# A change to a kernel

A Trainium2 kernel in Tile for eight cores. Each change is traced through the code before it is run; then its result is given, and at the end why.

## The inputs

From the reference program:

~~~python
D_MODEL = 1024
BATCH = 1
SEQ = 512
DEPTH = 2
CTX_LEN = 256
GRID_W = 64
SGU_HEADS = 4
SGU_HEAD_DIM = 64
SGU_W = SGU_HEADS * SGU_HEAD_DIM
CHUNK = 128
FNET_GROUPS = 4
FNET_GROUP_DIM = 64
FNET_W = FNET_GROUPS * FNET_GROUP_DIM
MLA_HEADS = 4
QK_NOPE_DIM = 128
QK_ROPE_DIM = 64
QK_DIM = QK_NOPE_DIM + QK_ROPE_DIM
V_DIM = 128
Q_LORA = 256
KV_LORA = 128
MLA_W = MLA_HEADS * V_DIM
Q_BLOCK = 128
ROPE_THETA = 10000.0
OFF_U = 0
OFF_V = OFF_U + SGU_W
OFF_F = OFF_V + SGU_W
OFF_Q = OFF_F + FNET_W
OFF_KV = OFF_Q + Q_LORA
OFF_KR = OFF_KV + KV_LORA
IN_W = OFF_KR + QK_ROPE_DIM
MIX_W = SGU_W + FNET_W + MLA_W
N_EXPERTS = 16
EC_FACTOR = 2
D_EXPERT = 512
EPS = 1e-6
kernel_name = "hybrid_dit_sgu_fnet_mla_ecmoe"
_drawn_inputs = setup_float32
def setup_float32(seed: int = 0) -> dict:
    key = jax.random.key(0)
    ks = jax.random.split(key, 22)
    def nrm(k, shape, scale):
        return jax.random.normal(k, shape, jnp.float32) * scale
    return {
        "x": nrm(ks[0], (BATCH, SEQ, D_MODEL), 1.0),
        "c": nrm(ks[1], (BATCH, D_MODEL), 1.0),
        "ctx": nrm(ks[2], (BATCH, CTX_LEN, D_MODEL), 1.0),
        "c_ctx": nrm(ks[3], (D_MODEL,), 1.0),
        "w_ada": nrm(ks[4], (DEPTH, D_MODEL, 6 * D_MODEL), 0.5 * D_MODEL ** -0.5),
        "b_ada": nrm(ks[5], (DEPTH, 6 * D_MODEL), 0.01),
        "w_in": nrm(ks[6], (DEPTH, D_MODEL, IN_W), D_MODEL ** -0.5),
        "sgu_norm": 1.0 + nrm(ks[7], (DEPTH, SGU_W), 0.01),
        "w_sgu": nrm(ks[8], (DEPTH, SGU_HEADS, CHUNK, CHUNK), CHUNK ** -0.5),
        "b_sgu": 1.0 + nrm(ks[9], (DEPTH, SGU_HEADS, CHUNK), 0.01),
        "q_lora_norm": 1.0 + nrm(ks[10], (DEPTH, Q_LORA), 0.01),
        "w_uq": nrm(ks[11], (DEPTH, Q_LORA, MLA_HEADS * QK_DIM), Q_LORA ** -0.5),
        "kv_lora_norm": 1.0 + nrm(ks[12], (DEPTH, KV_LORA), 0.01),
        "w_ukv": nrm(ks[13], (DEPTH, KV_LORA, MLA_HEADS * (QK_NOPE_DIM + V_DIM)), KV_LORA ** -0.5),
        "q_norm": 1.0 + nrm(ks[14], (DEPTH, QK_DIM), 0.01),
        "k_norm": 1.0 + nrm(ks[15], (DEPTH, QK_DIM), 0.01),
        "w_out": nrm(ks[16], (DEPTH, MIX_W, D_MODEL), MIX_W ** -0.5),
        "w_router": nrm(ks[17], (DEPTH, D_MODEL, N_EXPERTS), D_MODEL ** -0.5),
        "w_gate": nrm(ks[18], (DEPTH, N_EXPERTS, D_MODEL, D_EXPERT), D_MODEL ** -0.5),
        "w_up": nrm(ks[19], (DEPTH, N_EXPERTS, D_MODEL, D_EXPERT), D_MODEL ** -0.5),
        "w_down": nrm(ks[20], (DEPTH, N_EXPERTS, D_EXPERT, D_MODEL), D_EXPERT ** -0.5),
    }
def setup_float32(seed=0):
    import zlib
    import numpy as np
    out = dict(_drawn_inputs(seed))
    spreads = {}
    factors = {'ctx': 4.679,
     'b_ada': 4.495,
     'sgu_norm': 8.0,
     'b_sgu': 8.0,
     'q_lora_norm': 8.0,
     'kv_lora_norm': 8.0,
     'q_norm': 8.0,
     'k_norm': 8.0}
    for name, (base, spread) in spreads.items():
        noise = np.random.default_rng([zlib.crc32(name.encode()), seed]).standard_normal(out[name].shape)
        drawn = base * np.exp(spread * noise) if base else spread * noise
        out[name] = __import__('jax').numpy.asarray(drawn.astype(out[name].dtype))
    for name, factor in factors.items():
        out[name] = (out[name] * factor).astype(out[name].dtype)
    return out
def setup_inputs():
    return {k: jnp.asarray(v).astype(jnp.bfloat16) for k, v in setup_float32(0).items()}
~~~

## The kernel

This version passes the check below. Parts that the changes do not touch are left out, as marked.

~~~python
import numpy as np
import concourse.bass as bass
from concourse import mybir
F32, F16, BF, I32 = mybir.dt.float32, mybir.dt.float16, mybir.dt.bfloat16, mybir.dt.int32
ACT = mybir.ActivationFunctionType
ALU = mybir.AluOpType
AX = mybir.AxisListType
GROUPS = [list(range(8))]
CORES = ("core_a", "core_b", "hbm")
GC = 0.7978845608028654
def input_shard_spec():
    return {
# ... lines 13 to 28 left out
    c5, s5 = dft(512, 512 ** -0.5)
# ... lines 30 to 52 left out
    sel = np.zeros((4, 3, 128))
# ... lines 54 to 71 left out
def kernel(tc, ins, outs):
    nc = tc.nc
    V, S, G, PE = nc.vector, nc.scalar, nc.gpsimd, nc.tensor
# ... lines 75 to 80 left out
    with es:
        cst = es.enter_context(tc.sbuf_pool(name="cst", bufs=1))
        wp = es.enter_context(tc.sbuf_pool(name="wp", bufs=1))
        mp = es.enter_context(tc.sbuf_pool(name="mp", bufs=2))
        st = es.enter_context(tc.sbuf_pool(name="st", bufs=1))
        w2 = es.enter_context(tc.sbuf_pool(name="w2", bufs=2))
        sm = es.enter_context(tc.sbuf_pool(name="sm", bufs=4))
        ps = es.enter_context(tc.psum_pool(name="ps", bufs=8))
        es.enter_context(tc.manual_schedule(engines={mybir.EngineType.PE, mybir.EngineType.SP, mybir.EngineType.Pool}))
        def bank(dt=F32):
            n = 512 if dt == F32 else 1024
            return ps.tile([128, n], dt, name="bank", tag="bank")
        def bc(ap, shape):
            return ap.to_broadcast(shape)
        def pw(out, x, eps, psum=True):
            (V if psum else G).tensor_scalar(out, x, eps, None, ALU.add)
# ... lines 97 to 102 stand in the diff
        id32 = cst.tile([128, 128], F32, name="id32")
        load(id32[:], tabs["id32"][:, :])
# ... lines 105 to 121 stand in the diff
            d["wukv"] = wp.tile([128, 4, 256], BF, name="wukv", tag="wukv")
            if gate is not None:
                G.tensor_copy(d["wukv"][0:1, 0, 0:1], gate)
            load(d["wukv"][:], ins["w_ukv"][l].rearrange("p (h f) -> p h f", h=4))
            d["wuq"] = wp.tile([128, 2, 4, 192], BF, name="wuq", tag="wuq")
            load(d["wuq"][:], ins["w_uq"][l].rearrange("(t p) (h f) -> p t h f", p=128, h=4))
        def load_in(l, part, gate=None):
            d = L[l]
            wv = ins["w_in"][l].rearrange("(t p) f -> p t f", p=128)
            a, z = ((768, 1216), (0, 768))[part]
            w = wp.tile([128, 8, z - a], BF, name="win", tag=f"win{part}")
            d[f"win{part}"] = w
            if gate is not None:
                G.tensor_copy(w[0:1, 0, 0:1], gate)
            load(w[:], wv[:, :, a:z])
        def load_s(l):
            d = L[l]
            d["wsx"] = st.tile([64, 4, 128], BF, name="wsx", tag="wsx")
            load(d["wsx"][:], ins["w_sgu"][l, :, bass.ds((pid % 2) * 64, 64), :].rearrange("h p q -> p h q"))
            if l == 0:
                d["wsc"] = st.tile([32, 4, 128], BF, name="wsc")
                load(d["wsc"][:], ins["w_sgu"][l, :, bass.ds((pid % 4) * 32, 32), :].rearrange("h p q -> p h q"))
        def load_n(l):
            d = L[l]
            d["sgn"] = st.tile([96, 256], BF, name=f"sgn{l}")
            load(d["sgn"][:], ins["sgu_norm"][l].partition_broadcast(96))
            d["bsx"] = st.tile([4, 64], BF, name=f"bsx{l}")
            load(d["bsx"][:], ins["b_sgu"][l, :, bass.ds((pid % 2) * 64, 64)])
            if l == 0:
                d["bsc"] = st.tile([4, 32], BF, name="bsc")
                load(d["bsc"][:], ins["b_sgu"][l, :, bass.ds((pid % 4) * 32, 32)])
        def load_out(l, half, gate=None):
# ... lines 154 to 163 left out
        def load_moe(l, e, which, gate=None):
            d = L[l]
            for w in which:
                nm, src = {"g": ("wg", ins["w_gate"]), "u": ("wu", ins["w_up"]), "d": ("wd", ins["w_down"])}[w]
                a = mp.tile([128, 4, 1024] if w == "d" else [128, 8, 512], BF, name=nm, tag=nm)
                if gate is not None:
                    G.tensor_copy(a[0:1, 0, 0:1], gate)
# ... lines 171 to 177 stand in the diff
        load(vrow[6:8, :], ins["k_norm"][:, 0:128])
        load(vrow[8:10, :], ins["kv_lora_norm"][:, :])
        rrow = cst.tile([4, 64], BF, name="rrow")
        load(rrow[0:2, :], ins["q_norm"][:, 128:192])
# ... lines 182 to 189 stand in the diff
        V.memset(ones[:], 1.0)
        onesd = cst.tile([128, 1], BF, name="onesd")
# ... lines 192 to 199 left out
        qrz = [cst.tile([128, 2, 2, 128], F16, name=f"qrz{i}") for i in range(2)]
        for q in qrz:
            G.memset(q[:], 0.0)
        def stage_s(l):
            d = L[l]
            d["wst"] = st.tile([64, 4, 4, 128], BF, name="wst", tag="part1")
            G.memset(d["wst"][:], 0.0)
            if l == 0:
                d["wsct"] = st.tile([32, 4, 2, 128], BF, name="wsct", tag="vC")
                G.memset(d["wsct"][:], 0.0)
        stage_s(0)
        def gelu2(x, shape, tag):
            a = w2.tile(shape, F32, name="g_a", tag=tag + "a", bufs=1)
            S.activation(a[:], x, ACT.Square, scale=(0.044715 * GC) ** 0.5)
            V.scalar_tensor_tensor(a[:], a[:], GC, x, ALU.add, ALU.mult)
            S.activation(a[:], a[:], ACT.Tanh)
            V.scalar_tensor_tensor(a[:], a[:], 1.0, x, ALU.add, ALU.mult)
            return a
        def warm(n):
            b = bank()
            for _ in range(n):
                PE.matmul(b[:].rearrange("p (a f) -> p a f", a=4), id16[:], id16[:].unsqueeze(1).to_broadcast([128, 4, 128]), start=True, stop=True)
# ... lines 222 to 242 left out
        def modulate(xv, rb, mod, part, nt, lo, xn=None):
# ... lines 244 to 274 left out
        id_bf = cst.tile([128, 128], BF, name="id_bf")
# ... lines 276 to 282 stand in the diff
        PE.transpose(cb[:, 0:16], csil[:], id32[0:16, 0:16])
        chl = cst.tile([128, 8, 2, 2], F16, name="chl")
        cv = cb[:, 0:16].rearrange("p (t d) -> p d t", t=2)
        V.tensor_scalar(chl[:, :, 0, :], cv, 0.5, None, ALU.mult)
# ... lines 287 to 293 stand in the diff
            S.copy(bcol[:], bb[:, 0:6])
# ... lines 295 to 304 left out
        def ada_recv(cc, sem, mod, mine):
            inc = cc.remote_dma_broadcast_einops(mod[:].rearrange("p (r i) t -> p r (i t)", r=8), mine[:].rearrange("p i t -> p (i t)"),
                                                 remote_sem=sem, repeat="R p f -> S p R f")
            cc.wait_inc(sem, inc, acquire=[mod[:]])
# ... lines 309 to 322 left out
        with tc.collective(replica_groups=GROUPS, shared_outs=[mod[:]], sems=1) as cc:
            ada_recv(cc, cc.sems[0], mod, mine0)
# ... lines 325 to 327 left out
        sel = cst.tile([4, 384], F16, name="sel")
# ... lines 329 to 336 left out
        load(iota[:], tabs["iota"][:, :])
# ... lines 338 to 346 stand in the diff
            sv = rrow[:].rearrange("p (b s i) -> p b s i", b=2, s=2)
# ... lines 348 to 353 left out
        vcol = cst.tile([128, 20], F32, name="vcol")
# ... lines 355 to 358 left out
            rt = d["rt"] = st.tile([128, 4, 96], F32, name=f"rt{l}", tag="rt")
# ... lines 360 to 370 left out
        def prep_qr(l, eng):
            d = L[l]
            wqr = d["wqr"] = wp.tile([128, 2, 2, 256], BF, name="wqr", tag="wqr")
            for kt in range(2):
                qs = d["wuq"][:, kt, :, 128:192]
                eng.tensor_copy(wqr[:, kt, 0, :].rearrange("p (h f) -> p h f", h=4), qs)
                dv = wqr[:, kt, 1, :].rearrange("p (h b s i) -> p h b s i", h=4, b=2, s=2)
                sv = qs.rearrange("p h (b s i) -> p h b s i", b=2, s=2)
                for s in range(2):
                    eng.tensor_copy(dv[:, :, :, s, :], sv[:, :, :, 1 - s, :])
        def prep_u(l):
            d = L[l]
            wukT = d["wukT"] = wp.tile([128, 4, 128], BF, name="wukT", tag="wukT")
            b = bank(BF)
            for h in range(4):
                PE.transpose(b[:, h * 128:(h + 1) * 128], d["wukv"][:, h, 0:128], id_bf[:])
            S.copy(wukT[:].rearrange("p h f -> p (h f)"), b[:, 0:512])
        def prep_n(l):
            d = L[l]
            bs = d["bs"] = st.tile([4, 96], F16, name=f"bs{l}")
            S.copy(bs[:, 0:64], d["bsx"][:])
            if l == 0:
                S.copy(bs[:, 64:96], d["bsc"][:])
# ... lines 394 to 418 left out
        def ag_rows(cc, sem, dst, src, p0, p1, j):
            inc = cc.remote_dma_broadcast_einops(dst[:], src[p0:p1, :].rearrange_multi_partition("(p j) f -> p j f", j=j),
                                                 remote_sem=sem, repeat="R p j f -> S (R p) j f")
            cc.wait_inc(sem, inc, acquire=[dst[:]])
        for l in range(2):
            last = l == 1
            d = L[l]
            TQ = 64 if last else 96
# ... lines 427 to 431 left out
            if l == 0:
# ... lines 433 to 438 stand in the diff
            aT = st.tile([128, 8, 384], F16, name="aT", tag="rx8")
            aK = st.tile([4, 8, 192], F16, name="aK", tag="aK")
            kX = st.tile([128, 4, 128], F16, name="kX", tag="kX")
            kC = st.tile([128, 2, 128], F16, name="kC", tag="kC")
            vX = st.tile([128, 4, 512], F16, name="vX", tag="rx4")
            vC = st.tile([128, 2, 512], F16, name="vC", tag="vC")
            win1 = d["win1"]
            bvf, bu = bank(), bank()
            sets = [(0, 64)] + ([] if last else [(64, 32)])
            QA, QR, RQ = [], qrz, []
# ... lines 449 to 454 stand in the diff
                    for dt in range(8):
# ... lines 456 to 462 stand in the diff
            ckp = w2.tile([128, 96], F32, name="ckp", tag="ckp", bufs=1)
# ... lines 464 to 469 left out
            kr = w2.tile([128, 2, 96], F32, name="kr", tag="kr", bufs=1)
# ... lines 471 to 474 left out
            bks = bank()
# ... lines 476 to 517 stand in the diff
                for qx in (qh, ql):
# ... lines 519 to 521 left out
            for o in range(2):
                for hp in range(2):
                    k = 0
                    for qx in (qh, ql):
                        for kt in range(2):
                            c0 = (o * 2 + hp) * 96
                            PE.matmul(bqr[:, c0:c0 + TQ], d["wqr"][:, kt, o, hp * 128:(hp + 1) * 128], qx[:, kt, 0:TQ], start=k == 0, stop=k == 3)
# ... lines 529 to 544 stand in the diff
            ra = w2.tile([128, 2, 96], F32, name="ra", tag="ra", bufs=1)
            rb_ = w2.tile([128, 2, 96], F32, name="rbq", tag="rbq", bufs=1)
# ... lines 547 to 554 stand in the diff
            vf(range(0, 4))
            bqa = bank()
            for h in range(4):
                PE.matmul(bqa[:, h * 96:h * 96 + TQ], d["wukT"][:, h, :], nh[:, h, 0:TQ], start=True, stop=False)
# ... lines 559 to 585 stand in the diff
                for b_ in range(nb):
                    PE.matmul(brq[:, b_:b_ + 1], sqn[:, b_ * hpb:(b_ + 1) * hpb, :].rearrange("p h n -> p (h n)"), ones[:], start=True, stop=True)
                    for hq in range(hpb):
                        h = b_ * hpb + hq
                        rows = slice((h % 2) * 64, (h % 2) * 64 + 64)
                        o = brh[hq * n:(hq + 1) * n, b_:b_ + 1]
# ... lines 592 to 676 stand in the diff
                    A, nj, wt = (vX, 4, d["wsT"]) if si == 0 else (vC, 2, d.get("wcT"))
# ... lines 678 to 695 left out
            def fft2(ft):
                bf2 = bank()
                for c0, n, o in [(0, 64, 0)] + ([] if last else [(64, 32, 128)]):
# ... lines 699 to 731 stand in the diff
                tmp2 = w2.tile([128, 8, 96], F32, name="tmp", tag="xn", bufs=1)
                for hb in range(2):
# ... lines 734 to 740 left out
                    for t, c0, c1 in conds(TQ):
                        g = mod[:, 16 + hb * 4:20 + hb * 4, t:t + 1].to_broadcast([128, 4, c1 - c0])
                        V.tensor_tensor(tmp[:, :, c0:c1], pv[:, :, c0:c1], g, ALU.mult)
                    eng = G if half == 0 else V
                    eng.tensor_tensor(x1[:, hb * 4:hb * 4 + 4, 0:TQ], tmp[:, :, 0:TQ], base[:, hb * 4:hb * 4 + 4, 0:TQ], ALU.add)
            if l == 0:
                stage_s(1)
            out_part(0, xT)
            for si, (c0, n) in enumerate(sets):
                bo = bank()
                keys = ([kX[:, j, :] for j in range(4)] if si == 0 else []) + [kC[:, j, :] for j in range(2)]
# ... lines 752 to 766 left out
            cc_ = tc.collective(replica_groups=GROUPS, shared_outs=souts, sems=4)
# ... lines 768 to 784 left out
            hs_ = st.tile([96, 1024], F16, name="hs", tag="hs")
            S.copy(hs_[0:TQ, 0:512], bh[0:TQ, 0:512])
            V.tensor_copy(hs_[0:TQ, 512:1024], bh[0:TQ, 512:1024])
            s0, s1, s2, s3 = cc.sems
            for sem, dst, src, p0, p1, j in [(s0, gX, aff, 0, 64, 4), (s1, gC, aff, 64, 96, 2), (s2, hX, hs_, 0, 64, 4), (s3, hC, hs_, 64, 96, 2)]:
                if not (last and p0 == 64):
# ... lines 791 to 798 stand in the diff
            for gt, nj, cap, nmx in jobs:
# ... lines 800 to 803 left out
                rows = []
                for e in (1, 0):
                    br = bank()
                    for j in range(nj):
# ... lines 808 to 817 stand in the diff
                s_ = st.tile([128, nj, 2, cap], F16, name="ssel" + nmx, tag="tokv" if nmx == "x" else "sselc")
# ... lines 819 to 830 left out
                G.tensor_scalar(oh[:], own[:], 0.5, None, ALU.mult)
# ... lines 832 to 841 stand in the diff
                bx = bank()
# ... lines 843 to 866 left out
            for e in range(2):
# ... lines 868 to 875 left out
                V.scalar_tensor_tensor(th[:, 0:4 * E], th[:, 0:4 * E], 1.0, bg[:, 0:4 * E], ALU.add, ALU.mult)
# ... lines 877 to 882 stand in the diff
                    for ft in range(4):
                        PE.matmul(by[0:E, :], hid[e][:, ft, 0:E], d[f"wd{e}"][:, ft, nb * 512:(nb + 1) * 512], start=ft == 0, stop=ft == 3)
                    (S.copy if e == 0 else V.tensor_copy)(yx[e * 64:e * 64 + 64, nb * 512:(nb + 1) * 512], by[0:64, :])
                    if not last:
                        (V.tensor_copy if e == 0 else S.copy)(yc[e * 32:e * 32 + 32, nb * 512:(nb + 1) * 512], by[64:96, :])
# ... lines 888 to 893 stand in the diff
                ada_recv(cch, cch.sems[2], mod1, mine1)
                ada_fix(mod1)
            for hb in range(2):
                part = st.tile([128, 8, 4, TQ], F16, name="part", tag="rx8" if hb == 0 else "part1")
# ... lines 898 to 914 left out
                inc = cch.remote_dma_broadcast_einops(rec[hb][:], part[:].rearrange("p s d n -> p s (d n)"), remote_sem=cch.sems[hb],
                                                      rearrange="R p S f -> S p R f")
                cch.wait_inc(cch.sems[hb], inc, acquire=[rec[hb][:]])
            cc.__exit__(None, None, None)
            if not last:
                load_out(1, 0, part[0:1, 0, 3, 0:1])
                load_out(1, 1)
                load_moe(1, 0, "g")
# ... lines 923 to 928 stand in the diff
                xv = [b_[:, 0:4 * TQ].rearrange("p (d n) -> p d n", d=4) for b_ in bs2]
# ... lines 930 to 941 left out
        cc = tc.collective(replica_groups=GROUPS, shared_outs=[f[:] for f in fin], sems=2)
        cch = cc.__enter__()
        for hb in range(2):
# ... lines 945 to 951 left out
            inc = cch.remote_dma_broadcast_einops(fin[hb][:], fo[:], remote_sem=cch.sems[hb], repeat="R p f -> S p R f")
            cch.wait_inc(cch.sems[hb], inc, acquire=[fin[hb][:]])
# ... lines 954 to 956 left out
~~~

## The check

Each version is built for the chip and then run in the instruction-level simulator with its race detector on. The run must end, and the outputs must be finite and agree with the reference within bounds. A version can fail by a data race, a semaphore race, a deadlock, NaN or inf, wrong values, a read of memory that it has not written, or a refusal by the build. The simulator fills memory that was never written with NaN and refuses most reads of bytes that still belong to an earlier tile. Tile gives a tile its slot at its first write; tiles of one tag take their slots in the order in which the code first writes them, while other ready work may be reordered; a deadlock over slots is found when the kernel is built.

## Change 1, to the kernel above

~~~diff
--- before.py
+++ after.py
@@ -97,6 +97,20 @@
             G.tensor_tensor(out, out, mhalf[0:out.shape[0], 0:out.shape[1]], ALU.pow)
         def load(dst, src):
             nc.sync.dma_start(dst, src)
+        wada, brow = [None, None], [None, None]
+        def load_ada(l, part, gate=None):
+            wv = ins["w_ada"][l].rearrange("(t p) f -> p t f", p=128)
+            if part == 0:
+                wada[l] = []
+            w = wp.tile([128, 8, 384], BF, name="wada", tag=f"wada{part}")
+            if gate is not None:
+                G.tensor_copy(w[0:1, 0, 0:1], gate)
+            load(w[:], wv[:, :, part * 384:(part + 1) * 384])
+            wada[l].append(w)
+            if part == 0:
+                brow[l] = st.tile([6, 128], BF, name=f"brow{l}")
+                load(brow[l][:], ins["b_ada"][l].rearrange("(t p) -> t p", p=128))
+        load_ada(0, 0)
         crow = cst.tile([16, 128], BF, name="crow")
         load(crow[0:8, :], ins["c"][0, :].rearrange("(t p) -> t p", p=128))
         load(crow[8:16, :], ins["c_ctx"][:].rearrange("(t p) -> t p", p=128))
@@ -105,17 +119,7 @@
         xtok = st.tile([96, 1024], BF, name="xtok", tag="hs")
         load(xtok[0:64, :], ins["x"][0, :, :])
         load(xtok[64:96, :], ins["ctx"][0, :, :])
-        wada, brow = [None, None], [None, None]
-        def load_ada(l):
-            wv = ins["w_ada"][l].rearrange("(t p) f -> p t f", p=128)
-            wada[l] = []
-            brow[l] = st.tile([6, 128], BF, name=f"brow{l}")
-            load(brow[l][:], ins["b_ada"][l].rearrange("(t p) -> t p", p=128))
-            for h in range(2):
-                w = wp.tile([128, 8, 384], BF, name="wada", tag=f"wada{h}")
-                load(w[:], wv[:, :, h * 384:(h + 1) * 384])
-                wada[l].append(w)
-        load_ada(0)
+        load_ada(0, 1)
         L = [dict(), dict()]
         def load_u(l, gate=None):
             d = L[l]
@@ -171,7 +175,9 @@
                     gate = None
                 load(a[:], src[l, e].rearrange("(t p) f -> p t f", p=128))
                 d[nm + str(e)] = a
+        load_s(0)
         load_in(0, 0)
+        load_u(0)
         vrow = cst.tile([10, 128], BF, name="vrow")
         load(vrow[0:4, :], ins["q_lora_norm"].rearrange("l (t p) -> (l t) p", p=128))
         load(vrow[4:6, :], ins["q_norm"][:, 0:128])
@@ -182,8 +188,6 @@
         load(rrow[2:4, :], ins["k_norm"][:, 128:192])
         rope = cst.tile([128, 192], F32, name="rope")
         load(rope[:], tabs["rope"][bass.ds(pid, 1), :, :].rearrange("o p f -> (o p) f"))
-        load_u(0)
-        load_s(0)
         mhalf = cst.tile([128, 4], F32, name="mhalf")
         G.memset(mhalf[:], -0.5)
         ones = cst.tile([128, 1], BF, name="ones")
@@ -276,7 +280,7 @@
         V.tensor_copy(id_bf[:], id32[:])
         id16 = cst.tile([128, 128], F16, name="id16")
         V.tensor_copy(id16[:], id32[:])
-        csil = cst.tile([16, 128], F32, name="csil")
+        csil = w2.tile([16, 128], F32, name="csil", tag="sqn64", bufs=1)
         S.activation(csil[:], crow[:], ACT.Tanh, scale=0.5)
         V.scalar_tensor_tensor(csil[:], csil[:], 1.0, crow[:], ALU.add, ALU.mult)
         cb = bank()
@@ -287,7 +291,7 @@
         V.scalar_tensor_tensor(chl[:, :, 1, :], cv, 0.5, chl[:, :, 0, :], ALU.mult, ALU.subtract)
         def ada_mine(l):
             bb = bank()
-            brf = sm.tile([6, 128], F32, name="brf", tag="brf", bufs=1)
+            brf = w2.tile([6, 128], F32, name="brf", tag="gu64a", bufs=1)
             S.copy(brf[:], brow[l][:])
             PE.transpose(bb[:, 0:6], brf[:], id32[0:6, 0:6])
             bcol = sm.tile([128, 6], F32, name="bcol", tag="bcol")
@@ -338,9 +342,9 @@
         load_r(0)
         load_r(1)
         load_out(0, 0)
-        vrf = cst.tile([10, 128], F32, name="vrf")
+        vrf = w2.tile([10, 128], F32, name="vrf", tag="ol256", bufs=1)
         S.copy(vrf[:], vrow[:])
-        rrf = cst.tile([4, 2, 128], F32, name="rrf")
+        rrf = w2.tile([4, 2, 128], F32, name="rrf", tag="junk", bufs=1)
         S.copy(rrf[:, 0, :].rearrange("p (g f) -> p g f", g=2), rrow[:].unsqueeze(1).to_broadcast([4, 2, 64]))
         for g in range(2):
             dv = rrf[:, 1, g * 64:(g + 1) * 64].rearrange("p (b s i) -> p b s i", b=2, s=2)
@@ -433,6 +437,7 @@
                 prep_qr(0, G)
                 prep_n(0)
             win0, rt = d["win0"], d["rt"]
+            warm(7)
             tokk = st.tile([96, 128], F16, name="tokk", tag="tokk")
             rkm = st.tile([4, 2, 96], F16, name="rkm", tag="rkm")
             tokv = st.tile([96, 512], F16, name="tokv", tag="tokv")
@@ -449,6 +454,8 @@
             cc_ = tc.collective(replica_groups=GROUPS, shared_outs=[aT[:], aK[:], kX[:], kC[:], vX[:]] + ([] if last else [vC[:]]), sems=6)
             cc = cc_.__enter__()
             s0, s1, s2, s3, s4, s5 = cc.sems
+            ms = tc.manual_schedule(engines={mybir.EngineType.DVE, mybir.EngineType.Activation})
+            ms.__enter__()
             bkv, bkr, bq = bank(), [bank(), bank()], [bank(), bank()]
             def proj(o, w, n):
                 for i, hx in enumerate((hh, hl)):
@@ -456,7 +463,6 @@
                         PE.matmul(o, w(dt), hx[:, dt, 0:n], start=dt == 0 and i == 0, stop=dt == 7 and i == 1)
             def proj_q(kt):
                 proj(bq[kt][:, 0:TQ], lambda dt: win0[:, dt, kt * 128:128 + kt * 128], TQ)
-            warm(7)
             proj(bkv[:, 0:96], lambda dt: win0[:, dt, 256:384], 96)
             sqk = w2.tile([128, 96], F32, name="sqk", tag="sqk", bufs=1)
             S.activation(sqk[:], bkv[:, 0:96], ACT.Square)
@@ -476,42 +482,45 @@
             PE.transpose(bks[:, 0:96], bc(rkc0[:], [96, 128]), id32[0:96, 0:96])
             msgT = st.tile([128, 4, 96], F16, name="msgT", tag="msgT")
             ck = w2.tile([128, 96], F32, name="ck", tag="ck", bufs=1)
+            V.tensor_tensor(kr[:, 1, :], bkr[1][:, 0:96], rt[:, 3, :], ALU.mult)
             V.tensor_tensor(ck[:], ckp[:], bks[:, 0:96], ALU.mult)
+            V.tensor_tensor(kr[:, 0, :], kr[:, 0, :], kr[:, 1, :], ALU.add)
             V.tensor_copy(msgT[:, 0, :], ck[:])
-            V.tensor_tensor(kr[:, 1, :], bkr[1][:, 0:96], rt[:, 3, :], ALU.mult)
+            S.copy(msgT[:, 2, :], kr[:, 0, :])
             V.tensor_tensor(msgT[:, 1, :], ck[:], msgT[:, 0, :], ALU.subtract)
-            V.tensor_tensor(kr[:, 0, :], kr[:, 0, :], kr[:, 1, :], ALU.add)
-            V.tensor_copy(msgT[:, 2, :], kr[:, 0, :])
             V.tensor_tensor(msgT[:, 3, :], kr[:, 0, :], msgT[:, 2, :], ALU.subtract)
             proj_q(0)
+            i0 = cc.remote_dma_broadcast_einops(aT[:], msgT[:].rearrange("p a n -> p (a n)"), remote_sem=s0, repeat="R p f -> S p R f")
+            cc.wait_inc(s0, i0, acquire=[aT[:]])
             qh = w2.tile([128, 2, 96], F16, name="qh", tag="qh", bufs=1)
             ql = w2.tile([128, 2, 96], F16, name="ql", tag="ql", bufs=1)
             sqp = w2.tile([128, 2, 96], BF, name="sqp", tag="sqp", bufs=1)
-            i0 = cc.remote_dma_broadcast_einops(aT[:], msgT[:].rearrange("p a n -> p (a n)"), remote_sem=s0, repeat="R p f -> S p R f")
-            cc.wait_inc(s0, i0, acquire=[aT[:]])
+            def q_split(kt):
+                col = vcol[:, l * 2 + kt:l * 2 + kt + 1]
+                S.activation(qh[:, kt, 0:TQ], bq[kt][:, 0:TQ], ACT.Copy, scale=col)
+                V.scalar_tensor_tensor(ql[:, kt, 0:TQ], bq[kt][:, 0:TQ], col, qh[:, kt, 0:TQ], ALU.mult, ALU.subtract)
             bkn = bank()
             for h in range(4):
                 PE.matmul(bkn[:, h * 96:(h + 1) * 96], d["wukv"][:, h, 0:128], msgT[:, 0, :], start=True, stop=True)
             btk = bank(F16)
             PE.transpose(btk[0:96, 0:128], msgT[:, 0, :], id16[:])
             proj_q(1)
+            q_split(0)
             sqn_ = w2.tile([128, 4, 96], F32, name="sqkn", tag="sqkn", bufs=1)
             S.activation(sqn_[:].rearrange("p h n -> p (h n)"), bkn[:, 0:384], ACT.Square, scale=192 ** -0.5)
             V.tensor_copy(tokk[:], btk[0:96, 0:128])
+            q_split(1)
             ag_rows(cc, s1, kX, tokk, 0, 64, 4)
             ag_rows(cc, s2, kC, tokk, 64, 96, 2)
             if l == 0:
                 load_out(0, 1, tokk[0:1, 0:1])
-            for kt in range(2):
-                col = vcol[:, l * 2 + kt:l * 2 + kt + 1]
-                S.activation(qh[:, kt, 0:TQ], bq[kt][:, 0:TQ], ACT.Copy, scale=col)
-                V.scalar_tensor_tensor(ql[:, kt, 0:TQ], bq[kt][:, 0:TQ], col, qh[:, kt, 0:TQ], ALU.mult, ALU.subtract)
             brk = bank()
             for h in range(4):
                 PE.matmul(brk[0:96, 0:4], sqn_[:, h, :], oneh[:, h, :], start=h == 0, stop=False)
             PE.matmul(brk[0:96, 0:4], sqr_[0:64, :], oneh[0:64, 4, :], start=False, stop=True)
             rkc = sm.tile([96, 4], F32, name="rkc", tag="rkc", bufs=1)
-            pw(rkc[:], brk[0:96, 0:4], 1e-6)
+            S.copy(rkc[:], brk[0:96, 0:4])
+            pw(rkc[:], rkc[:], 1e-6, False)
             bqn, bqr = bank(), bank()
             for h in range(4):
                 k = 0
@@ -529,16 +538,10 @@
                             k += 1
             brf_ = bank()
             PE.transpose(brf_[0:4, 0:96], rkc[:], id32[0:96, 0:96])
-            V.tensor_copy(rkm[:, 0, :], brf_[0:4, 0:96])
-            V.tensor_tensor(rkm[:, 1, :], brf_[0:4, 0:96], rkm[:, 0, :], ALU.subtract)
-            i3 = cc.remote_dma_broadcast_einops(aK[:], rkm[:].rearrange("p a n -> p (a n)"), remote_sem=s3, repeat="R p f -> S p R f")
-            cc.wait_inc(s3, i3, acquire=[aK[:]])
             qnv = bqn[:, 0:384].rearrange("p (h n) -> p h n", h=4)[:, :, 0:TQ]
             qrv = bqr[:, 0:384].rearrange("p (o h n) -> p o h n", o=2, h=2)[:, :, :, 0:TQ]
             nh = w2.tile([128, 4, 96], F16, name="nh", tag="nh", bufs=1)
             nl = w2.tile([128, 4, 96], F16, name="nl", tag="nl", bufs=1)
-            if l == 0:
-                load_moe(0, 0, "g", tokk[0:1, 0:1])
             kcol = vcol[:, 18 + l:19 + l]
             S.activation(nh[:, :, 0:TQ], qnv, ACT.Copy, scale=kcol)
             V.scalar_tensor_tensor(nl[:, :, 0:TQ], qnv, kcol, nh[:, :, 0:TQ], ALU.mult, ALU.subtract)
@@ -547,8 +550,14 @@
             V.tensor_tensor(ra[:, :, 0:TQ], qrv[:, 0, :, :], rt[:, 0, 0:TQ].unsqueeze(1).to_broadcast([128, 2, TQ]), ALU.mult)
             V.tensor_tensor(rb_[:, :, 0:TQ], qrv[:, 1, :, :], rt[:, 1, 0:TQ].unsqueeze(1).to_broadcast([128, 2, TQ]), ALU.mult)
             V.tensor_tensor(ra[:, :, 0:TQ], ra[:, :, 0:TQ], rb_[:, :, 0:TQ], ALU.add)
+            V.tensor_copy(rkm[:, 0, :], brf_[0:4, 0:96])
+            V.tensor_tensor(rkm[:, 1, :], brf_[0:4, 0:96], rkm[:, 0, :], ALU.subtract)
             for kt in range(2):
                 S.activation(sqp[:, kt, 0:TQ], bq[kt][:, 0:TQ], ACT.Square, scale=(192e-6 / 256) ** 0.5)
+            i3 = cc.remote_dma_broadcast_einops(aK[:], rkm[:].rearrange("p a n -> p (a n)"), remote_sem=s3, repeat="R p f -> S p R f")
+            cc.wait_inc(s3, i3, acquire=[aK[:]])
+            if l == 0:
+                load_moe(0, 0, "g", tokk[0:1, 0:1])
             def vf(dts):
                 for dt in dts:
                     PE.matmul(bvf[0:TQ, :], hh[:, dt, 0:TQ], win1[:, dt, 256:768], start=dt == 0, stop=dt == 7)
@@ -559,27 +568,97 @@
                 PE.matmul(bqa[:, h * 96:h * 96 + TQ], d["wukT"][:, h, :], nl[:, h, 0:TQ], start=False, stop=True)
             vf(range(4, 8))
             qav = bqa[:, 0:384].rearrange("p (h n) -> p h n", h=4)
-            for si, (c0, n) in enumerate(sets):
+            def q_final(si):
+                c0, n = sets[si]
                 qa = w2.tile([128, 2, 4, n], F16, name="qa", tag=f"qa{n}", bufs=1)
                 S.copy(qa[:, 0, :, :], qav[:, :, c0:c0 + n])
-                V.tensor_tensor(qa[:, 1, :, :], qav[:, :, c0:c0 + n], qa[:, 0, :, :], ALU.subtract)
-                QA.append(qa)
                 qr = qrz[si]
+                parts = []
                 for g in range(2):
                     rows = slice(g * 64, g * 64 + 64)
                     for hs in ((slice(0, 2),) if n == 64 else (slice(0, 1), slice(1, 2))):
                         cc0 = g * 64 if n == 64 else (2 * hs.start + g) * 32
-                        S.copy(qr[rows, hs, 0, cc0:cc0 + n], ra[rows, hs, c0:c0 + n])
-                        V.tensor_tensor(qr[rows, hs, 1, cc0:cc0 + n], ra[rows, hs, c0:c0 + n], qr[rows, hs, 0, cc0:cc0 + n], ALU.subtract)
+                        parts.append((rows, hs, cc0))
+                for rows, hs, cc0 in parts:
+                    G.tensor_copy(qr[rows, hs, 0, cc0:cc0 + n], ra[rows, hs, c0:c0 + n])
+                V.tensor_tensor(qa[:, 1, :, :], qav[:, :, c0:c0 + n], qa[:, 0, :, :], ALU.subtract)
+                for rows, hs, cc0 in parts:
+                    V.tensor_tensor(qr[rows, hs, 1, cc0:cc0 + n], ra[rows, hs, c0:c0 + n], qr[rows, hs, 0, cc0:cc0 + n], ALU.subtract)
+                QA.append(qa)
+            sqr = w2.tile([128, 2, 96], BF, name="sqr", tag="sqr", bufs=1)
+            S.activation(sqr[:, :, 0:TQ], qrv[:, 0, :, :], ACT.Square)
+            sqns = []
+            for c0, n in sets:
+                sqns.append(w2.tile([128, 4, n], BF, name="sqn", tag=f"sqn{n}", bufs=1))
+            S.activation(sqns[0][:], qnv[:, :, 0:64], ACT.Square)
+            q_final(0)
             for ft in range(2):
                 for dt in range(8):
                     PE.matmul(bu[:, ft * 96:ft * 96 + TQ], win1[:, dt, ft * 128:(ft + 1) * 128], hh[:, dt, 0:TQ], start=dt == 0, stop=dt == 7)
-            sqr = w2.tile([128, 2, 96], BF, name="sqr", tag="sqr", bufs=1)
-            S.activation(sqr[:, :, 0:TQ], qrv[:, 0, :, :], ACT.Square)
-            def q_scale(si):
+            def gelu_a(x, shape, tag):
+                a = w2.tile(shape, F32, name="g_a", tag=tag + "a", bufs=1)
+                S.activation(a[:], x, ACT.Square, scale=(0.044715 * GC) ** 0.5)
+                V.scalar_tensor_tensor(a[:], a[:], GC, x, ALU.add, ALU.mult)
+                S.activation(a[:], a[:], ACT.Tanh)
+                return a
+            def gelu_b(a, x):
+                V.scalar_tensor_tensor(a[:], a[:], 1.0, x, ALU.add, ALU.mult)
+            gvx, gux = bvf[0:TQ, 0:256], bu[:, 0:192].rearrange("p (f n) -> p f n", f=2)[:, :, 0:TQ]
+            g2 = gelu_a(gvx, [TQ, 256], "gv")
+            if not last:
+                S.activation(sqns[1][:], qnv[:, :, 64:96], ACT.Square)
+                q_final(1)
+            gelu_b(g2, gvx)
+            ssv = sm.tile([96, 2], F32, name="ssv", tag="ssv")
+            junk = w2.tile([128, 512], BF, name="junk", tag="junk", bufs=1)
+            S.activation(junk[0:TQ, 0:256], g2[:], ACT.Square, scale=1.0 / 16, accum_out=ssv[0:TQ, 0:1])
+            S.copy(tokv[0:TQ, 256:512], bvf[0:TQ, 256:512])
+            pw(ssv[0:TQ, 1:2], ssv[0:TQ, 0:1], 4e-6, False)
+            mix = st.tile([128, 8, 96], F16, name="mix", tag="mix")
+            kTv = aT[:].rearrange("p r (a n) -> p a r n", a=4)
+            rkv4 = aK[:].rearrange("p r (a n) -> p a r n", a=2)
+            PT = [st.tile([128, 6, 256], F16, name="PTx", tag="PTx")]
+            if not last:
+                PT.append(st.tile([128, 2, 128], F16, name="PTc", tag="PTc"))
+            class Job:
+                pass
+            def job(si, hp):
+                J = Job()
+                J.si, J.hp = si, hp
+                J.blocks = [(0, 64, 0), (64, 32, 512)] if si == 0 else [(64, 32, 0)]
+                J.W = 768 if si == 0 else 256
+                return J
+            def j_scores(J):
+                hs = slice(2 * J.hp, 2 * J.hp + 2) if J.si == 0 else slice(0, 4)
+                qa, qr = QA[J.si], QR[J.si]
+                J.bk = []
+                for c0, n, o in J.blocks:
+                    bk = bank()
+                    terms = [(qa[:, a, hs, :].rearrange("p h n -> p (h n)"), kTv[:, b, :, c0:c0 + n]) for a, b in ((0, 0), (1, 0), (0, 1))]
+                    for p_ in ((J.hp,) if J.si == 0 else (0, 1)):
+                        terms += [(qr[:, p_, a, :], kTv[:, 2 + b, :, c0:c0 + n]) for a, b in ((0, 0), (1, 0), (0, 1))]
+                    for k, (a, b) in enumerate(terms):
+                        PE.matmul(bk[:, 0:8 * n].rearrange("p (r n) -> p r n", r=8), a, b, start=k == 0, stop=k == len(terms) - 1)
+                    J.bk.append(bk)
+            def j_sel(J):
+                sl = sel[:, J.hp * 128:(J.hp + 1) * 128] if J.si == 0 else sel[:, 256:384]
+                J.rkb = []
+                for c0, n, o in J.blocks:
+                    brr = bank()
+                    for a in range(2):
+                        PE.matmul(brr[:, 0:8 * n].rearrange("p (r n) -> p r n", r=8), sl, rkv4[:, a, :, c0:c0 + n], start=a == 0, stop=a == 1)
+                    rkb = w2.tile([128, 512], F32, name="rkb", tag="rkb", bufs=2)
+                    S.copy(rkb[:, 0:8 * n], brr[:, 0:8 * n])
+                    J.rkb.append(rkb)
+            def j_max(J):
+                J.sc = w2.tile([128, J.W], F32, name="sc", tag="sc768")
+                J.mx = sm.tile([128, 3], F32, name="mx", tag="mx")
+                for bi, (c0, n, o) in enumerate(J.blocks):
+                    V.tensor_tensor_reduce(J.sc[:, o:o + 8 * n], J.bk[bi][:, 0:8 * n], J.rkb[bi][:, 0:8 * n], 1.0,
+                                           -3e38 if bi == 0 else J.mx[:, 0:1], ALU.mult, ALU.max, J.mx[:, bi:bi + 1])
+            def q_sums(si):
                 c0, n = sets[si]
-                sqn = w2.tile([128, 4, n], BF, name="sqn", tag=f"sqn{n}", bufs=1)
-                S.activation(sqn[:], qnv[:, :, c0:c0 + n], ACT.Square)
+                sqn = sqns[si]
                 nb = 2 if n == 64 else 1
                 hpb = 4 // nb
                 brq, brh = bank(), bank()
@@ -592,85 +671,76 @@
                         for kt in range(2):
                             PE.matmul(o, sqp[:, kt, c0:c0 + n], ones[:], start=kt == 0, stop=False)
                         PE.matmul(o, sqr[rows, h // 2, c0:c0 + n], ones[rows, :], start=False, stop=True)
+                return nb, brq, brh
+            def q_scale(si, nb, brq, brh):
                 v1 = sm.tile([128, 2], F32, name="v1", tag=f"v1{nb}")
                 V.tensor_scalar(v1[:, 0:nb], brq[:, 0:nb], 192e-12, None, ALU.add)
                 V.tensor_tensor(v1[:, 0:nb], v1[:, 0:nb], brh[:, 0:nb], ALU.add)
                 rq = sm.tile([128, 2], F32, name="rq", tag=f"rq{nb}")
                 G.tensor_tensor(rq[:, 0:nb], v1[:, 0:nb], mhalf[:, 0:nb], ALU.pow)
                 RQ.append(rq)
-            def send_v():
-                g2 = gelu2(bvf[0:TQ, 0:256], [TQ, 256], "gv")
-                S.copy(tokv[0:TQ, 256:512], bvf[0:TQ, 256:512])
-                ssv = sm.tile([96, 2], F32, name="ssv", tag="ssv")
-                junk = w2.tile([128, 512], BF, name="junk", tag="junk", bufs=1)
-                S.activation(junk[0:TQ, 0:256], g2[:], ACT.Square, scale=1.0 / 16, accum_out=ssv[0:TQ, 0:1])
-                pw(ssv[0:TQ, 1:2], ssv[0:TQ, 0:1], 4e-6, False)
-                V.scalar_tensor_tensor(tokv[0:TQ, 0:256], g2[:], ssv[0:TQ, 1:2], d["sgn"][0:TQ, :], ALU.mult, ALU.mult)
-                ag_rows(cc, s4, vX, tokv, 0, 64, 4)
-                if not last:
-                    ag_rows(cc, s5, vC, tokv, 64, 96, 2)
-                cc_.__exit__(None, None, None)
-                if l == 0:
-                    load_moe(0, 0, "ud", tokv[0:1, 0:1])
-                    load_moe(0, 1, "gud")
-                    load_ada(1)
-                    load_u(1)
-                    load_s(1)
-                    load_n(1)
-                    load_in(1, 0)
+            def j_exp(J):
+                J.rqs = RQ[J.si][:, J.hp:J.hp + 1] if J.si == 0 else RQ[J.si][:, 0:1]
+                V.scalar_tensor_tensor(J.mx[:, 2:3], J.mx[:, len(J.blocks) - 1:len(J.blocks)], -1.0, J.rqs, ALU.mult, ALU.mult)
+                J.pr = w2.tile([128, J.W], F16, name="pr", tag=f"pr{J.W}")
+                J.rs = sm.tile([128, 1], F32, name="rsum", tag="rsum")
+                S.activation(J.pr[:], J.sc[:], ACT.Exp, bias=J.mx[:, 2:3], scale=J.rqs, accum_out=J.rs[:])
+            def j_diag(J):
+                ri = sm.tile([128, 1], F32, name="rinv", tag="rinv")
+                V.reciprocal(ri[:], J.rs[:])
+                J.dg = w2.tile([128, 128], F16, name="dg", tag="dg", bufs=3)
+                V.tensor_scalar(J.dg[:], id16[:], ri[:], None, ALU.mult)
+            def j_trans(J):
+                tl = []
+                if J.si == 0:
+                    xj = J.pr[:, 0:512].rearrange("p (q j) -> p j q", j=4)
+                    tl += [xj[:, j, :] for j in range(4)]
+                    cv_ = J.pr[:, 512:768].rearrange("p (q j) -> p j q", j=2)
                 else:
-                    load_moe(1, 0, "ud", tokv[0:1, 0:1])
-                    load_moe(1, 1, "gud")
-                return gelu2(bu[:, 0:192].rearrange("p (f n) -> p f n", f=2)[:, :, 0:TQ], [128, 2, TQ], f"gu{TQ}")
-            mix = st.tile([128, 8, 96], F16, name="mix", tag="mix")
-            kTv = aT[:].rearrange("p r (a n) -> p a r n", a=4)
-            rkv4 = aK[:].rearrange("p r (a n) -> p a r n", a=2)
-            def scores(bk, si, hp, c0, n, hs):
-                qa, qr = QA[si], QR[si]
-                terms = [(qa[:, a, hs, :].rearrange("p h n -> p (h n)"), kTv[:, b, :, c0:c0 + n]) for a, b in ((0, 0), (1, 0), (0, 1))]
-                for p_ in ((hp,) if hp is not None else (0, 1)):
-                    terms += [(qr[:, p_, a, :], kTv[:, 2 + b, :, c0:c0 + n]) for a, b in ((0, 0), (1, 0), (0, 1))]
-                for k, (a, b) in enumerate(terms):
-                    PE.matmul(bk[:, 0:8 * n].rearrange("p (r n) -> p r n", r=8), a, b, start=k == 0, stop=k == len(terms) - 1)
-            PT = [st.tile([128, 6, 256], F16, name="PTx", tag="PTx")]
-            if not last:
-                PT.append(st.tile([128, 2, 128], F16, name="PTc", tag="PTc"))
-            work = [(0, 0), (0, 1)] + ([] if last else [(1, None)])
-            probs = []
-            for si, hp in work:
-                blocks = [(0, 64, 0), (64, 32, 512)] if si == 0 else [(64, 32, 0)]
-                W = 768 if si == 0 else 256
-                sc = w2.tile([128, W], F32, name="sc", tag="sc768")
-                mx = sm.tile([128, 3], F32, name="mx", tag="mx")
-                hs = slice(2 * hp, 2 * hp + 2) if si == 0 else slice(0, 4)
-                sl = sel[:, hp * 128:(hp + 1) * 128] if si == 0 else sel[:, 256:384]
-                bks_ = []
-                for c0, n, o in blocks:
-                    bk = bank()
-                    scores(bk, si, hp, c0, n, hs)
-                    bks_.append(bk)
-                if hp != 1:
-                    q_scale(si)
-                if hp == 0:
-                    u2 = send_v()
-                for bi, (c0, n, o) in enumerate(blocks):
-                    brr = bank()
-                    for a in range(2):
-                        PE.matmul(brr[:, 0:8 * n].rearrange("p (r n) -> p r n", r=8), sl, rkv4[:, a, :, c0:c0 + n], start=a == 0, stop=a == 1)
-                    rkb = w2.tile([128, 512], F32, name="rkb", tag="rkb", bufs=2)
-                    S.copy(rkb[:, 0:8 * n], brr[:, 0:8 * n])
-                    V.tensor_tensor_reduce(sc[:, o:o + 8 * n], bks_[bi][:, 0:8 * n], rkb[:, 0:8 * n], 1.0, -3e38 if bi == 0 else mx[:, 0:1],
-                                           ALU.mult, ALU.max, mx[:, bi:bi + 1])
-                rqs = RQ[si][:, hp:hp + 1] if si == 0 else RQ[si][:, 0:1]
-                V.scalar_tensor_tensor(mx[:, 2:3], mx[:, len(blocks) - 1:len(blocks)], -1.0, rqs, ALU.mult, ALU.mult)
-                pr = w2.tile([128, W], F16, name="pr", tag=f"pr{W}")
-                rs = sm.tile([128, 1], F32, name="rsum", tag="rsum")
-                S.activation(pr[:], sc[:], ACT.Exp, bias=mx[:, 2:3], scale=rqs, accum_out=rs[:])
-                ri = sm.tile([128, 1], F32, name="rinv", tag="rinv")
-                V.reciprocal(ri[:], rs[:])
-                dg = w2.tile([128, 128], F16, name="dg", tag="dg")
-                V.tensor_scalar(dg[:], id16[:], ri[:], None, ALU.mult)
-                probs.append((si, hp, pr, dg))
+                    cv_ = J.pr[:, 0:256].rearrange("p (q j) -> p j q", j=2)
+                tl += [cv_[:, j, :] for j in range(2)]
+                bts = [bank(), bank()] if J.si == 0 else [bank()]
+                for k, a in enumerate(tl):
+                    PE.matmul(bts[k // 4][:, (k % 4) * 128:(k % 4 + 1) * 128], a, J.dg[:], start=True, stop=True)
+                for i, b_ in enumerate(bts):
+                    nk = min(4, len(tl) - 4 * i)
+                    dst = PT[J.si][:, 4 * i:4 * i + nk, J.hp * 128:(J.hp + 1) * 128] if J.si == 0 else PT[J.si][:]
+                    (S.copy if i == 0 else V.tensor_copy)(dst, b_[:, 0:nk * 128].rearrange("p (k n) -> p k n", k=nk))
+            jobs_ = [job(0, 0), job(0, 1)] + ([] if last else [job(1, None)])
+            J0, J1 = jobs_[0], jobs_[1]
+            j_scores(J0)
+            V.scalar_tensor_tensor(tokv[0:TQ, 0:256], g2[:], ssv[0:TQ, 1:2], d["sgn"][0:TQ, :], ALU.mult, ALU.mult)
+            ag_rows(cc, s4, vX, tokv, 0, 64, 4)
+            if not last:
+                ag_rows(cc, s5, vC, tokv, 64, 96, 2)
+            cc_.__exit__(None, None, None)
+            j_sel(J0)
+            qs = q_sums(0)
+            q_scale(0, *qs)
+            if l == 0:
+                load_moe(0, 0, "ud", tokv[0:1, 0:1])
+                load_moe(0, 1, "gud")
+            else:
+                load_moe(1, 0, "ud", tokv[0:1, 0:1])
+                load_moe(1, 1, "gud")
+            j_max(J0)
+            j_exp(J0)
+            j_scores(J1)
+            u2 = gelu_a(gux, [128, 2, TQ], f"gu{TQ}")
+            gelu_b(u2, gux)
+            j_sel(J1)
+            j_diag(J0)
+            if not last:
+                Jc = jobs_[2]
+                j_scores(Jc)
+                j_sel(Jc)
+                qs = q_sums(1)
+            j_max(J1)
+            j_exp(J1)
+            if not last:
+                q_scale(1, *qs)
+                j_max(Jc)
+                j_exp(Jc)
             def sgu(ft):
                 bz = bank()
                 for si, (c0, n) in enumerate(sets):
@@ -699,33 +769,19 @@
                     for a in range(2):
                         PE.matmul(bf2[:, c0:c0 + n], fblk[:, a * 128:(a + 1) * 128], bff[ft][:, o + a * n:o + a * n + n], start=a == 0, stop=a == 1)
                 V.tensor_copy(mix[:, 2 + ft, 0:TQ], bf2[:, 0:TQ])
-            def probs_t(si, hp, pr, dg):
-                bt = bank()
-                tl = []
-                if si == 0:
-                    xj = pr[:, 0:512].rearrange("p (q j) -> p j q", j=4)
-                    tl += [xj[:, j, :] for j in range(4)]
-                    cv_ = pr[:, 512:768].rearrange("p (q j) -> p j q", j=2)
-                else:
-                    cv_ = pr[:, 0:256].rearrange("p (q j) -> p j q", j=2)
-                tl += [cv_[:, j, :] for j in range(2)]
-                bts = [bt, bank()] if si == 0 else [bt]
-                for k, a in enumerate(tl):
-                    PE.matmul(bts[k // 4][:, (k % 4) * 128:(k % 4 + 1) * 128], a, dg[:], start=True, stop=True)
-                for i, b_ in enumerate(bts):
-                    nk = min(4, len(tl) - 4 * i)
-                    dst = PT[si][:, 4 * i:4 * i + nk, hp * 128:(hp + 1) * 128] if si == 0 else PT[si][:]
-                    (S.copy if i == 0 else V.tensor_copy)(dst, b_[:, 0:nk * 128].rearrange("p (k n) -> p k n", k=nk))
             sgu(0)
-            probs_t(*probs[0])
+            j_trans(J0)
+            j_diag(J1)
             sgu(1)
             fft1(0)
-            probs_t(*probs[1])
+            j_trans(J1)
             fft1(1)
+            if not last:
+                j_diag(Jc)
+                j_trans(Jc)
             fft2(0)
-            if not last:
-                probs_t(*probs[2])
             fft2(1)
+            ms.__exit__(None, None, None)
             x1 = st.tile([128, 8, 96], F32, name="xT", tag="xT", bufs=2)
             def out_part(half, base):
                 w = d[f"wout{half}"]
@@ -791,8 +847,13 @@
                     ag_rows(cc, sem, dst, src, p0, p1, j)
             cc_.__exit__(None, None, None)
             if l == 0:
-                load_in(1, 1, hs_[0:1, 0:1])
-                mine1 = ada_mine(1)
+                load_ada(1, 0, hs_[0:1, 0:1])
+                load_ada(1, 1)
+                load_u(1)
+                load_s(1)
+                load_n(1)
+                load_in(1, 0)
+                load_in(1, 1)
             jobs = [(gX, 4, 64, "x")] + ([] if last else [(gC, 2, 32, "c")])
             Ssel, Sgt, Sg = [], [], []
             rk_ = []
@@ -808,10 +869,7 @@
                         PE.transpose(br[:, j * 128:(j + 1) * 128], own[:, j, e:e + 1].to_broadcast([128, 128]), id32[:])
                     rows.append(br)
                 rk_.append((own, oneg, rows))
-            if l == 0:
-                prep_u(1)
-                prep_s(1)
-            warm(6 if l == 0 else 8)
+            warm(8)
             for (gt, nj, cap, nmx), (own, oneg, rows) in zip(jobs, rk_):
                 N = nj * 128
                 rank = st.tile([128, 2, nj], F32, name="rank" + nmx, tag="rank" + nmx)
@@ -832,10 +890,6 @@
                 G.tensor_tensor(sg[:].rearrange("p j e c -> p (j e) c"), s_[:].rearrange("p j e c -> p (j e) c"),
                                 oh[:].rearrange("p j e -> p (j e)").unsqueeze(2).to_broadcast([128, nj * 2, cap]), ALU.mult)
                 Ssel.append(s_), Sg.append(sg)
-            if l == 0:
-                prep_in(1, G)
-                prep_qr(1, G)
-                prep_n(1)
             E = 64 if last else 96
             xs = st.tile([128, 8, 2, 96], BF, name="xs", tag="PTx")
             for hb in range(2):
@@ -877,6 +931,8 @@
                 hid[e] = w2.tile([128, 4, 96], BF, name="hid", tag="pr768")
                 V.tensor_tensor(hid[e][:, :, 0:E], th[:, 0:4 * E].rearrange("p (f n) -> p f n", f=4),
                                 bu_[:, 0:4 * E].rearrange("p (f n) -> p f n", f=4), ALU.mult)
+            if not last:
+                mine1 = ada_mine(1)
             for nb in range(2):
                 for e in range(2):
                     by = bank()
@@ -888,6 +944,10 @@
             rec = [wp.tile([128, 8, 4 * TQ], F16, name="rec", tag=f"wada{hb}") for hb in range(2)]
             if not last:
                 mod1 = st.tile([128, 48, 2], F32, name="mod1")
+            if not last:
+                prep_in(1, G)
+                prep_qr(1, G)
+                prep_n(1)
             cc = tc.collective(replica_groups=GROUPS, shared_outs=[r[:] for r in rec] + ([] if last else [mod1[:]]), sems=2 if last else 3)
             cch = cc.__enter__()
             if not last:
@@ -923,6 +983,8 @@
                 bs2 = [bank(), bank()]
                 for hb in range(2):
                     PE.matmul(bs2[hb][:, 0:4 * TQ], id32[:], x1[:, hb * 4:hb * 4 + 4, 0:TQ].rearrange("p d n -> p (d n)"), start=True, stop=False)
+                prep_u(1)
+                prep_s(1)
                 for hb in range(2):
                     for r in range(8):
                         PE.matmul(bs2[hb][:, 0:4 * TQ], id16[:], rec[hb][:, r, :], start=False, stop=r == 7)
~~~

### Trace

1. Hunks in order.
- load_ada is split by part, with an optional gate; tags wada0/wada1.
- load_s(0) and load_u(0) move earlier on the SP queue.
- csil, brf, vrf and rrf move to w2 tags sqn64, gu64a, ol256 and junk.
- warm(7) moves up; a manual order covers DVE and Activation from the first collective to after fft2(1).
- Key and query work is reordered; rkc goes through S.copy and then Pool.
- q_final, q_sums, gelu_a/gelu_b and the Job helpers replace scores, send_v and probs_t; dg has 3 slots.
- Layer-1 loads move after the hs_ exchange, gated by hs_.
- ada_mine(1) moves after hid; prep_in, prep_qr and prep_n(1) go before the collective that shares rec and mod1; prep_u(1) and prep_s(1) go after the bs2 identity matmuls.

2. Are the borrowed tags large enough? csil is 128 fp32, 512 B; sqn64 is 4*64 bf16, 512 B. brf is 512 B; gu64a is 2*64 fp32, 512 B. rrf is 256 fp32, 1024 B; junk is 512 bf16, 1024 B. vrf is 512 B under ol256, whose other user is left out. The readers of csil, brf(0) and rrf that are printed come before the later tiles of those tags. No trouble is visible here.

3. Is the new rkc chain legal? `S.copy(rkc[:], brk[0:96, 0:4])` moves PSUM to SBUF, and `pw(rkc[:], rkc[:], 1e-6, False)` then runs on Pool with SBUF operands only. The PSUM page forbids Pool any PSUM operand, and none is given. The in-place add and the pow each stay on their own partitions. In q_final, `G.tensor_copy(qr[rows, hs, 0, ...], ra[rows, hs, ...])` is also SBUF to SBUF, since ra is a w2 tile. The V.tensor_tensor after it reads the same slice, which is a tracked dependency.

4. Can the eight banks run out in the attention part? bvf and bu take slots only at their first writes. At bqr the live ones are bq0, bq1, bqn, bqr; brf_ makes five. Its rkm copies and the sqp squares precede vf, so at bqa the set is bqn, bqr, bvf, bqa. sqr frees bqr before bu. At j_scores(J0) bu remains, bvf being read out by then; two score banks make three, j_sel at most five, q_sums(0) five after the rkb copies. j_max(J0) frees two before J1 writes.

5. rkb has bufs=2, and j_sel(Jc) writes a third before j_max(J1) reads the first two. Does that close a loop? ACT stops at Jc's S.copy until DVE runs j_max(J1). DVE before that needs gelu_b(u2) and j_diag(J0), whose ACT inputs are Tanh and Exp, already earlier on ACT. j_max(J1) needs J1's rkb, also earlier. PE may hold J1's 2, Jc's 1, brr, brq and brh: 6 of 8. The stop clears itself. sc768's third tile waits for J0's Exp, earlier on ACT.

6. The tag wada0 is used by wada(0), wada(1), rec of layer 0, rec of layer 1. ada_mine(1) now stands after hid and before the rec tiles are written, so wada(1) is consumed before them. load_ada(1, 1) has no gate but follows the gated load on SP; its slot was last read by ada_mine(0).

7. prep_s(1) has moved far; which slots does its input hold? stage_s(1), still before `out_part(0, xT)` in layer 0, does `d["wst"] = st.tile([64, 4, 4, 128], BF, name="wst", tag="part1")` and `G.memset(d["wst"][:], 0.0)`. The pool st has bufs=1, so wst(1) owns the only part1 slot from that memset. The same layer then writes `part = st.tile([128, 8, 4, TQ], F16, name="part", tag="rx8" if hb == 0 else "part1")` at hb=1. That first write needs wst(1) released, which follows wst(1)'s last access.

8. Who makes that last access? wsx(1) is loaded after the hs_ exchange, and sgu uses d["wsT"], so the step from wst to wsT is the staging preparation. prep_s's body is left out. Among the preparations, prep_in, prep_qr and prep_n belong to other operands; prep_s is the one named for stage_s. In the old order it ran before the rank code, well before part. In the new order it stands after both part exchanges and after `PE.matmul(bs2[hb][:, 0:4 * TQ], id32[:], x1[...], start=True, stop=False)`.

9. Could the later prep_s(1) still run first and free the slot? PE keeps written order. Part hb=1 is evacuated from 8*4*96 = 3072 fp32 sums per partition, 12288 B, at least 6 banks if the left-out matmuls fill PSUM densely; at 384 columns per s it is 8. None can be evacuated into part while wst(1) holds part1. bs2 then needs 2 more, reaching 8 in the dense case. prep_u(1), ahead of prep_s(1) on PE, calls `b = bank(BF)`: a ninth bank. With 8 banks for part, PE stops already at bs2[0]. Either way PE does not reach prep_s.

10. Pool gives a second loop if prep_s uses it: `load_out(1, 0, part[0:1, 0, 3, 0:1])` passes the hb=1 tile as gate, and load_out's body is left out, but its gate argument elsewhere feeds G.tensor_copy. Pool would wait for part before any later Pool work.

11. The cycle is: part hb=1 write, then release of wst(1), then prep_s(1), then PE's earlier bank requests, then evacuation of part. Layer 0 always has it; layer 1 does not stage again. In the older order the release preceded part, so no cycle existed.

12. The other points reached no fault. The part1 loop depends on no timing; one of its unseen links is that prep_s reads wst. The forecast is a deadlock over slots found when the kernel is built.

Verdict before the run: it deadlocks (chance of passing: 8 in 100).

### Result

The version deadlocked.

~~~text
concourse.bass_interp.DeadlockException: Deadlock detected!
Tile part_1597 (needed by I-1600, InstActivation from kernel.py::964) is waiting for a slot of tag 'part1' of pool 'st' (bufs=1); all of that tag's slots are held by wst_961.
Tile bank_1631 (needed by I-1633, InstMatmult from kernel.py::985) is waiting for a slot of tag 'bank' (without tag= or offset=, a tile's tag is its name) of pool 'ps' (bufs=8); all of that tag's slots are held by bank_1598, bank_1601, bank_1604, bank_1607, bank_1610, bank_1613, bank_1616, bank_1619.
If the tiles on a line above must be live at the same time, raise bufs= for their tag or give some of them another tag.
Core 0, ins I-1622, InstRemoteDMABroadcastHostgenTriggerAnt from kernel.py::975 deadlocked waiting for instruction I-1612, InstActivation from kernel.py::964 to complete in instruction I-1622
Core 0, ins I-1622, InstRemoteDMABroadcastHostgenTriggerAnt from kernel.py::975 deadlocked waiting for instruction I-1609, InstActivation from kernel.py::972 to complete in instruction I-1622
Core 0, ins I-1622, InstRemoteDMABroadcastHostgenTriggerAnt from kernel.py::975 deadlocked waiting for instruction I-1606, InstTensorScalarPtr from kernel.py::966 to complete in instruction I-1622
Core 0, ins I-1622, InstRemoteDMABroadcastHostgenTriggerAnt from kernel.py::975 deadlocked waiting for instruction I-1621, InstActivation from kernel.py::972 to complete in instruction I-1622
Core 0, ins I-1622, InstRemoteDMABroadcastHostgenTriggerAnt from kernel.py::975 deadlocked waiting for instruction I-1603, InstTensorScalarPtr from kernel.py::974 to complete in instruction I-1622
Core 0, ins I-1622, InstRemoteDMABroadcastHostgenTriggerAnt from kernel.py::975 deadlocked waiting for instruction I-1618, InstTensorScalarPtr from kernel.py::966 to complete in instruction I-1622
[cut]
~~~

## Trying a fix

Steps 7 to 9 found this: wst_961 holds `part1`, so part_1597 waits at line 964, and its eight undrained banks, bank_1598 to bank_1619, stop bank_1631 at line 985, the identity matmul ahead of `prep_s(1)`. The repair tried here is to read `wst` before `part`.

~~~diff
--- before.py
+++ after.py
@@ -946,4 +946,5 @@
                 mod1 = st.tile([128, 48, 2], F32, name="mod1")
             if not last:
+                prep_s(1)
                 prep_in(1, G)
                 prep_qr(1, G)
@@ -985,5 +986,4 @@
                     PE.matmul(bs2[hb][:, 0:4 * TQ], id32[:], x1[:, hb * 4:hb * 4 + 4, 0:TQ].rearrange("p d n -> p (d n)"), start=True, stop=False)
                 prep_u(1)
-                prep_s(1)
                 for hb in range(2):
                     for r in range(8):
~~~

`prep_s(1)` now follows the last `by` matmuls and precedes both `part` tiles, so the likely last reader of `wst` no longer waits behind them. Its `wsx` load is already issued by then, and the `by` banks drain without it. `prep_u(1)` stays, since `part` does not borrow its input's tag. The remaining risk is the unseen body of `prep_s`, or a fault that the deadlock hid in layer 1's new manual order. Chance of passing: 82 in 100.

The patched version passed the check.

The pass confirms that moving `prep_s(1)` alone opens the loop, and so bears out the inference that its left-out body reads `wst`; the patched version was not run on a chip. The patch cures the fault for the check. It gives up one part of the change, the place of `prep_s(1)` after both `part` exchanges, while `prep_u(1)` keeps its own. The old place before `warm(8)` also precedes `part`, but no run shown here tries it.

## Why change 1 failed

Tag `part1` of pool `st` has `bufs=1`, so a later tile of the tag gets the slot only after the last use of the earlier one, and an engine in `manual_schedule` cannot bring that use forward past a stalled instruction. The message shows the wait for the slot that `wst_961` holds, and the code puts PE in `manual_schedule`; the change placed `prep_s(1)` behind the stalled `bs2` matmul. Before the change `wst(1)` sat in `part1` as well, but `prep_s(1)` stood before the rank code, ahead of `part`.

On a chip. The build stops while the instructions are being ordered, so no program exists and nothing reaches a chip.

The trace in hindsight. Steps 7 to 9 and 11 decided it. Step 9 left two cases open; the message settles the one where all eight banks are full and PE stops at the `bs2` matmul, so the bank of `prep_u(1)` is not reached. Step 8 rested on the left-out body of `prep_s`: the message names the holder `wst_961` but not its last reader, and the pass of the patched version, which moves nothing but `prep_s(1)`, bears the step out. Step 10's Pool loop was hedged on left-out lines, and no line of the message printed here shows it. Step 2 left the other user of `ol256` open, and the patched version passed with that tag unchanged.

To carry over. When a preparation step is moved later on an engine in manual order, check whether a tile whose last use it makes holds a slot that a tile written before the new place needs, and whether the engine can reach the new place while that later tile, and the banks to be drained into it, still wait.
